# A change to a kernel

A Trainium2 kernel in raw Bass. Each change is traced through the code before it is run; then its result is given, and at the end why.

## The inputs

From the reference program:

~~~python
D_MODEL = 1024
BATCH = 1
SEQ = 256
DEPTH = 1
NSA_WIDTH = D_MODEL // 2
POOL_WIDTH = D_MODEL // 4
SGU_WIDTH = D_MODEL // 4
MIX_WIDTH = NSA_WIDTH + POOL_WIDTH + SGU_WIDTH
NSA_HEADS = 8
NSA_KV_GROUPS = 2
HEADS_PER_GROUP = NSA_HEADS // NSA_KV_GROUPS
HEAD_DIM = NSA_WIDTH // NSA_HEADS
KV_WIDTH = NSA_KV_GROUPS * HEAD_DIM
GATE_WIDTH = NSA_HEADS * 3
CMP_STRIDE = 16
CMP_LEN = 2 * CMP_STRIDE
CMP_HIDDEN = 2 * HEAD_DIM
SEL_BLOCK = 64
SEL_TOPK = 16
N_LOCAL_SEL = 2
SEL_RATIO = SEL_BLOCK // CMP_STRIDE
SEL_AGG = (1.0, 2.0, 2.0, 2.0, 1.0)
FORCE_SCORE = 1e9
WINDOW = 512
Q_BLOCK = 128
REL_BUCKETS = 32
REL_MAX_DIST = 1024
POOL_WINDOWS = (2, 4, 8, 16)
POOL_GROUPS = len(POOL_WINDOWS)
POOL_CH = POOL_WIDTH // POOL_GROUPS
SGU_GROUPS = 4
SGU_CH = SGU_WIDTH // SGU_GROUPS
SGU_CHUNK = 128
IN_WIDTHS = (NSA_WIDTH, KV_WIDTH, KV_WIDTH, KV_WIDTH, KV_WIDTH, KV_WIDTH, KV_WIDTH,
             GATE_WIDTH, POOL_WIDTH, SGU_WIDTH, SGU_WIDTH)
MEM_LEN = 256
def setup_inputs(seed=0):
    out = dict(first_inputs(seed))
    for name, value in second_inputs(seed + 1).items():
        if name != "x":
            out[name + "_2"] = value
    return out
def setup_inputs(seed=0):
    import zlib
    import numpy as np
    out = dict(_drawn_inputs(seed))
    spreads = {}
    factors = {'cmp_b1': 8.0,
     'cmp_b2': 8.0,
     'sgu_norm_b': 8.0,
     'conv_b': 6.864,
     'mlstm_head_norm_w_2': 7.432}
    for name, (base, spread) in spreads.items():
        noise = np.random.default_rng([zlib.crc32(name.encode()), seed]).standard_normal(out[name].shape)
        drawn = base * np.exp(spread * noise) if base else spread * noise
        out[name] = __import__('jax').numpy.asarray(drawn.astype(out[name].dtype))
    for name, factor in factors.items():
        out[name] = (out[name] * factor).astype(out[name].dtype)
    return out
~~~

## The kernel

This version passes the check below. Parts that the changes do not touch are left out, as marked.

~~~python
from contextlib import ExitStack
import concourse.bass as bass
from concourse import mybir
F32 = mybir.dt.float32
F32R = mybir.dt.float32r
ALU = mybir.AluOpType
ACT = mybir.ActivationFunctionType
AX = mybir.AxisListType
P = 128
S = 256
META = 16
T = META + S
D = 1024
KT = D // P
HEADS, GROUPS, HD = 8, 2, 64
NCMP = 15
CSTRIDE = 16
CMP_FIRST = P // CSTRIDE - 1
FFN_TILES = 22
E_TILES = 16
# ... lines 21 to 25 left out
STRIPS = 4
STRIP = P // STRIPS
SLOTS = 4
# ... lines 29 to 33 left out
CHUNK = {}
NCHUNKS = 0
for _name, _n in _LAYOUT:
    CHUNK[_name] = NCHUNKS
    NCHUNKS += _n
_TILES = dict(sgu_v=1, cmp=1, vsw=1, sgu_mix=1, pool_mix=2, mv=2, mv2=2, down=8, conv_out=8, lout=2)
TILE = {}
_t = 0
for _name, _n in _LAYOUT:
    TILE[_name] = _t
# ... lines 44 to 55 left out
NORM_X, NORM_MEM, NORM_MIX, NORM_X1, NORM_MEMOUT, NORM_X2, NORM_FFN, NORM_H0, NORM_H1, NORM_FINAL = range(10)
PRE_X, PRE_H1 = range(2)
RAW_X1, RAW_X2, RAW_H0, RAW_H1 = range(4)
ACT_MEM = 4
ACT_FFN = ACT_MEM + MEM_HEADS
# ... lines 61 to 67 stand in the diff
def span(k, w):
    return slice(k * w, (k + 1) * w) if isinstance(k, int) else bass.ds(k * w, w)
class Chain:
    def __init__(self, eng, sem):
        self.eng, self.sem, self.count = eng, sem, 0
        self.earlier = 0
    def begin_round(self, i, notes):
        self.earlier, self.body_end = notes * i, self.count + notes
    def end_rounds(self, rounds, notes):
        assert self.count == self.body_end
        self.earlier, self.count = 0, self.count + notes * (rounds - 1)
# ... lines 79 to 84 left out
    def link(self, ins):
        self.note(ins)
        self.wait()
def build(nc, weights, x_in, mem_in, meta_in, params, final_gain, rel_bias, onehot, out, bias_rows):
    with ExitStack() as ctx:
        def sb(name, shape, dt=F32):
            return ctx.enter_context(nc.sbuf_tensor(name, shape, dt))
        def sem(name):
            return ctx.enter_context(nc.semaphore(name))
# ... lines 94 to 96 left out
        w_hi = sb("w_hi", [P, SLOTS, D], F32R)
        w_lo = sb("w_lo", [P, SLOTS, D], F32R)
        XR = sb("XR", [P, KT, T])
        XH = sb("XH", [P, KT, T], F32R)
# ... lines 101 to 103 left out
        AH = sb("AH", [P, E_TILES * T], F32R)
        AL = sb("AL", [P, E_TILES * T], F32R)
        cst = sb("cst", [P, NCOLS])
        ident = sb("ident", [P, P])
        ones_d = sb("ones_d", [P, P])
# ... lines 109 to 111 left out
        SQ = sb("SQ", [P, KT, T])
        root = sb("root", [P, T // STRIPS])
        rstd = sb("rstd", [P, T])
        root_m = sb("root_m", [P, T])
        rstd_m = sb("rstd_m", [P, T])
        rb = sb("rb", [33, HEADS])
# ... lines 118 to 120 left out
        def col(name, i=0, w=1):
            return cst[:, COL[name] + i:COL[name] + i + w]
# ... lines 123 to 134 left out
        bias = ar(0, HEADS, S)
# ... lines 136 to 155 left out
        KTm = ar(8448, KT, S)
        VM = ar(0, KT, 2, P)
        hot = ar(10496, 512)
        vec = ar(11008, 512)
        stats = ar(11520, 2, 6)
        mv = ar(11532, 2, 2)
# ... lines 162 to 167 left out
        SS = sb("SS", [P, T])
        pick = sb("pick", [P, STRIPS])
        final_row = ar(3584, D)
        scaled = ar(0, 2, 512)
# ... lines 172 to 189 left out
        Ut = ar(1536, 2, S)
        cT = ar(0, T)
        CX = ar(512, T + 2)
        SZ = ar(1024, T)
        ZZ = ar(1536, T)
        Yc = ar(2048, T)
        Fc = ar(2560, T)
        rstd2 = ar(3072, T)
        lk = yv.rearrange("p (a b) -> p a b", a=KT)
        lq = sqv[:, 0:2048].rearrange("p (a b) -> p a b", a=KT)
# ... lines 200 to 222 left out
        ACC = [psum("acc0", 512), psum("acc1", 512)]
# ... lines 224 to 232 stand in the diff
            sem("rf_zero"), sem("sum_ready"), sem("cmp_hidden"), sem("cmp_copied"), sem("rest_pool"))
# ... lines 234 to 236 left out
        hi_ready, lo_ready, chunk_done = sem("hi_ready"), sem("lo_ready"), sem("chunk_done")
        evacuated = [sem("evacuated0"), sem("evacuated1")]
        consts_ready = sem("consts_ready")
# ... lines 240 to 246 stand in the diff
        mem_normed, mem_hi, mem_lo = sem("mem_normed"), sem("mem_hi"), sem("mem_lo")
        rstd_ready = sem("rstd_ready")
        y_ready, x_updated = sem("y_ready"), sem("x_updated")
        act_ready, act_hi, act_lo = sem("act_ready"), sem("act_hi"), sem("act_lo")
        bias_vec, bias_copied = sem("bias_vec"), sem("bias_copied")
# ... lines 252 to 276 left out
            [sem("final_ready0"), sem("final_ready1")])
# ... lines 278 to 283 stand in the diff
            eng.wait_ge(chunk_done, n + 1 + 4 * i)
        def freed(ins, t):
            ins.then_inc(evacuated[t % 2], 1)
        def wait_y(eng, update):
# ... lines 288 to 295 left out
        def raw_parts(lo):
            return (lambda k: XH[:, k, lo:T]), (lambda k: XL[:, k, lo:T])
        def l_in(part, lo):
            return lambda k: part[:, (8 + k) * T + lo:(9 + k) * T]
# ... lines 300 to 337 left out
        def _(pool):
            chain = Chain(pool, pool_steps)
            def sum_squares(ready, lo):
                ready(0)
                for m in range(1, KT - 1):
                    ready(m)
                    ins = nc.gpsimd.tensor_tensor(SS[:, lo:T], SQ[:, 0, lo:T] if m == 1 else SS[:, lo:T], SQ[:, m, lo:T], ALU.add)
# ... lines 345 to 354 stand in the diff
                    nc.gpsimd.tensor_tensor(l(k), SQ[:, k, lo:T], h(k).bitcast(F32), ALU.subtract).then_inc(rest_pool, 1)
            nc.gpsimd.memset(ones_d[:, :], 1.0 / D).then_inc(consts_ready, 1)
# ... lines 357 to 361 left out
            nc.gpsimd.affine_select(out=pick[:, :], in_=pick[:, :], compare_op=ALU.not_equal, fill=1.0, base=0,
                                    pattern=[[-STRIP, STRIPS]], channel_multiplier=1).then_inc(consts_ready, 1)
            nc.gpsimd.affine_select(out=ident[:, :], in_=ident[:, :], compare_op=ALU.not_equal, fill=1.0, base=0,
                                    pattern=[[-1, P]], channel_multiplier=1).then_inc(consts_ready, 1)
            nc.gpsimd.affine_select(out=sel[:, :, :], in_=sel[:, :, :], compare_op=ALU.not_equal, fill=1.0, base=0,
# ... lines 367 to 380 stand in the diff
            nc.gpsimd.memset(Sc[:, 0, :, CMP_FIRST:NCMP], MASKED).then_inc(sc_masked, 1)
# ... lines 382 to 407 left out
            for update, name in enumerate(("w_out", "mo", "down")):
                if name == "down":
                    def ffn_pool(p, i, hidden, rest):
# ... lines 411 to 414 left out
                        nc.gpsimd.tensor_tensor(rest, Ft[:, p % 2, :], hidden.bitcast(F32), ALU.subtract).then_inc(act_lo, 1)
                    with pool.Fori(0, 8) as i:
                        for p in (0, 1):
                            ffn_pool(p, i, a_hi(p + 2 * i), a_lo(p + 2 * i))
# ... lines 419 to 425 stand in the diff
            sum_squares(lambda m: pool.wait_ge(sq_ready, SQ_H1 + m + 1), 0)
            rest(PRE_H1, 0, l_in(AH, 0), l_in(AL, 0))
# ... lines 428 to 442 left out
        def _(act):
            chain = Chain(act, act_steps)
            def hi(n, i=0):
                act.wait_ge(weights_loaded[n % SLOTS], 16 * (n // SLOTS + 1) + 16 * i)
                if n >= SLOTS:
                    act.wait_ge(chunk_done, n - SLOTS + 1 + 4 * i)
                nc.scalar.activation(w_hi[:, n % SLOTS, :], raw[:, n % SLOTS, :], ACT.Copy).then_inc(hi_ready, 1)
            def ahead(n, i=0):
                if n + AHEAD < NCHUNKS:
# ... lines 452 to 479 stand in the diff
                if m == KT - 1:
                    wait_chunk(act, n)
                    nc.scalar.activation(SQ[:, m, META:T], acc(t)[:, 0:S], ACT.Square).then_inc(last_sq, 1)
# ... lines 483 to 498 left out
            for k in range(KT):
# ... lines 500 to 506 stand in the diff
                src = acc(t)[g * HD:(g + 1) * HD, 0:S]
                chain.note(nc.scalar.activation(KC2[0:HD, 0, g, :], src, ACT.Copy))
# ... lines 509 to 515 left out
            nc.scalar.activation(KTm[:, :, :], mem_raw, ACT.Square).then_inc(mem_sq, 1)
            ahead(CHUNK["vsw"])
# ... lines 518 to 525 stand in the diff
                n, t = CHUNK["q"] + j, TILE["q"] + j
                ahead(n)
# ... lines 528 to 533 stand in the diff
                    for r in range(4):
                        nc.scalar.activation(hc[:, :, r, 0:NCMP], OB[0][:, 0:32].rearrange("p (g c) -> p g c", g=2)[:, :, 0:NCMP],
                                             ACT.Gelu_apprx_tanh, bias=col("cmp_b1", 1)).then_inc(cmp_copied, 1)
# ... lines 537 to 612 left out
            def v_act(name, q):
                n, t = CHUNK[name] + 2 * q, TILE[name] + q
                wait_chunk(act, n + 1)
# ... lines 616 to 631 stand in the diff
# ... lines 632 to 670 left out
            for m in range(KT):
                n, t = CHUNK["mo"] + m, TILE["mo"] + m
# ... lines 673 to 687 stand in the diff
                    if hidden is not None:
                        (ffn_gelu, ffn_hidden)[v](p - 1, i, hidden)
# ... lines 690 to 703 left out
            for m in range(KT):
                n, t = CHUNK["down"] + 3 * m, TILE["down"] + m
                for c in range(3):
# ... lines 707 to 727 stand in the diff
# ... lines 728 to 730 left out
                nc.scalar.activation(XH[:, m, :], XR[:, m, :], ACT.Copy, scale=col("g_mlstm", m)).then_inc(raw_hi, 1)
# ... lines 732 to 813 left out
            for b in range(2):
                chain.link(square_half(2 + b))
                act.wait_ge(half_based, 1)
                nc.scalar.activation(small[:, 46 + b:47 + b], small[:, 42 + b:43 + b], ACT.Sqrt, bias=small[:, 44 + b:45 + b],
                                     scale=1.0 / D).then_inc(final_root, 1)
            for b in range(2):
                act.wait_ge(final_rstd, b + 1)
# ... lines 821 to 843 stand in the diff
                sum_strips(SS[:, T - w:T], w, True, False)
                last_ready()
                sum_strips(SQ[:, KT - 1, T - w:T], w, False, True).then_inc(stat_ready, 1)
            def stat_y(e, count):
                stat_sum(e, count, lambda: pe.wait_ge(last_sq, count), S)
# ... lines 849 to 861 stand in the diff
                    if between and j == KT // 2:
# ... lines 863 to 872 stand in the diff
# ... lines 873 to 886 left out
            def xh(k):
                return XH[:, k, META:T]
            def xl(k):
                return XL[:, k, META:T]
            def xha(k):
# ... lines 892 to 914 stand in the diff
                begin(n + 1, t, c == 0)
                o = acc(t)[0:64, 0:S].rearrange("p (r c) -> p r c", r=2)
                for k in range(KT):
                    j, cols = KT * c + k, slice(k * P, (k + 1) * P)
                    rows = slice(2048 + 64 * j, 2048 + 64 * (j + 1))
                    nc.tensor.matmul(o, AH[:, rows], slots(w_hi, n, cols), start=(j == 0), stop=False)
# ... lines 921 to 930 stand in the diff
                chunk(CHUNK["q"] + j, TILE["q"] + j, xh, xl, S)
# ... lines 932 to 941 left out
# ... lines 942 to 948 stand in the diff
# ... lines 949 to 1063 left out
            def raw_ready(u):
                return lambda k: pe.wait_ge(raw_lo, 8 * u + k + 1)
# ... lines 1066 to 1085 left out
            def m_pv(h):
# ... lines 1087 to 1091 left out
                for v in range(2):
                    for m in range(2):
# ... lines 1094 to 1104 stand in the diff
                    m_qk(1)
# ... lines 1106 to 1120 left out
            for m in range(KT):
                chunk(CHUNK["mo"] + m, TILE["mo"] + m, a_hi, a_lo, S,
                      ready=(lambda k: pe.wait_ge(act_lo, ACT_MEM + k // 2 + 1)) if m == 0 else None)
            stat_y(NORM_MEMOUT, 2)
# ... lines 1125 to 1139 stand in the diff
                          nk=min(8, FFN_TILES - 8 * c), total=FFN_TILES,
                          ready=(lambda k: pe.wait_ge(act_lo, ACT_FFN + k + 1)) if m == 0 else None)
            stat_y(NORM_FFN, 3)
# ... lines 1143 to 1157 stand in the diff
                          k0=8 * c, total=E_TILES, ready=(lambda k: pe.wait_ge(act_lo, ACT_CONV + k + 1)) if m == 0 else None)
            chunk(CHUNK["lgates"], TILE["lgates"], xha, xla, T, ready=raw_ready(RAW_H1))
            stat_sum(NORM_H1, 4, lambda: pe.wait_ge(sq_ready, SQ_H1 + KT), T)
# ... lines 1161 to 1167 stand in the diff
                        last = nc.tensor.transpose(OB[0][0:w, 4 * s:4 * s + 4], gA[0:LHEADS, lo:lo + w], ident[0:LHEADS, 0:LHEADS])
# ... lines 1169 to 1263 left out
        def _(dve):
# ... lines 1265 to 1270 left out
            def ahead(n, i=0):
                if n + AHEAD < NCHUNKS:
                    lo(n + AHEAD, i)
            def invert_root(e, w):
# ... lines 1275 to 1318 stand in the diff
            V.memset(rb[32:33, :], MASKED).then_inc(consts_ready, 1)
            V.memset(small[:, 158:159], EPS).then_inc(consts_ready, 1)
            lo(0)
# ... lines 1322 to 1328 stand in the diff
            ahead(CHUNK["kc"])
# ... lines 1330 to 1371 left out
# ... lines 1372 to 1382 stand in the diff
            dve.wait_ge(kc_zero, 1)
# ... lines 1384 to 1395 left out
            chain.wait()
# ... lines 1397 to 1402 stand in the diff
                if k < KT - 1:
# ... lines 1404 to 1538 left out
                V.tensor_tensor(a_lo(6 + j), vg[:, j, :], a_hi(6 + j).bitcast(F32), ALU.subtract).then_inc(mix_lo, 1)
# ... lines 1540 to 1550 stand in the diff
                V.tensor_reduce(small[:, 16 + 2 * h:18 + 2 * h], SC[:, (h % 2) * 512:(h % 2) * 512 + 512].rearrange("p (b m) -> p b m", b=2),
# ... lines 1552 to 1584 left out
            m_lo(3)
# ... lines 1586 to 1591 stand in the diff
            def ffn_dve(p, i, first=False):
                for v in range(2):
                    n, t = CHUNK["up"] + 2 * p + v, TILE["up"] + 2 * p + v
# ... lines 1595 to 1606 stand in the diff
                chain.link(V.scalar_tensor_tensor(out=dst[:, 1:S], in0=Ut[:, v, 0:S - 1], scalar=taps[:, span(p + 2 * i, 1), 4 * v + 1],
                                                  in1=dst[:, 1:S], op0=ALU.mult, op1=ALU.add))
                V.scalar_tensor_tensor(out=dst[:, 2:S], in0=Ut[:, v, 0:S - 2], scalar=taps[:, span(p + 2 * i, 1), 4 * v],
                                       in1=dst[:, 2:S], op0=ALU.mult, op1=ALU.add).then_inc(u_tapped, 1)
# ... lines 1611 to 1618 left out
            ffn_taps(FFN_TILES - 1, 1, 0)
# ... lines 1620 to 1658 stand in the diff
# ... lines 1659 to 1808 left out
    q, kc, vc, ks, vs, kw, vw, gt, pin, u, v = np.split(w, np.cumsum([512] + [128] * 6 + [24, 256, 256]), axis=1)
# ... lines 1810 to 1817 left out
    mv = lin(a["w_mv"][0])
    parts += lin(a["w_mk"][0]) + lin(a["w_out"][0]) + pairs_of("mv", mv[0:4]) + lin(a["w_mq"][0]) + pairs_of("mv2", mv[4:8])
    parts += lin(a["w_mo"][0])
    up = a["w_up"][0]
# ... lines 1822 to 1829 left out
    lq, lk, lv, lo, lz, lg = np.split(a["mlstm_in_w_2"][0], [1024, 2048, 4096, 6144, 8192], axis=1)
# ... lines 1831 to 1905 left out
~~~

## The check

Each version is built for the chip and then run in the instruction-level simulator with its race detector on. The run must end, and the outputs must be finite and agree with the reference within bounds. A version can fail by a data race, a semaphore race, a deadlock, NaN or inf, wrong values, a read of memory that it has not written, or a refusal by the build. The simulator fills memory that was never written with NaN and refuses most reads of bytes that still belong to an earlier tile. The race detector takes semaphore waits and drains, with what follows from them, as order. Queue order serves between TensorE's matmuls and transposes, except in the row-tile case below; on another engine it does not order a compute instruction's write after an earlier compute instruction's read, whatever the distance. It also counts as data races, when nothing orders them, two engines on one PSUM bank and 32-partition quadrant, reads included; two matmuls from different row tiles of one tiling mode into one bank and quadrant; and two Pool instructions in which different Q7 cores both read or both write the same 16 partitions, the cores being counted from each operand's start partition. A wait on an engine's compute instruction covers its earlier compute instructions. Most reads of SBUF or PSUM bytes last written under another tensor's name are refused, padding included.

## Change 1, to the kernel above

~~~diff
--- before.py
+++ after.py
@@ -61,7 +61,7 @@
 ACT_CONV = ACT_FFN + FFN_TILES
 ACT_LSTM = ACT_CONV + E_TILES
 SQ_H1, SQ_FINAL = 32, 40
-WARM, WARM_SPREAD = 7, 20
+WARM, WARM_SPREAD = 4, 10
 WARM_START, WARM_X = 10, 12
 L_KEYS = ((P, 0, 0), (P, P - META, S), (META, S - META, 2 * S - P + META))
 L_PROBS = 2 * S - P + 2 * META
@@ -224,9 +224,10 @@
         SC = psum("scores", 1024)
         PTB = psum("turned", 1024)
         OB = [psum("outs0", 512), psum("outs1", 512)]
-        spread_at = P
         def spread(w):
-            return OB[1][:, spread_at:spread_at + w]
+            return OB[0][:, 0:w]
+        def spread_mem():
+            return PTB[:, 512:512 + S]
         x_loaded = [sem("x_loaded0"), sem("x_loaded1")]
         meta_loaded, mem_loaded, params_loaded, gains_loaded = sem("meta_loaded"), sem("mem_loaded"), sem("params_loaded"), sem("gains_loaded")
         rf_zero, sum_ready, cmp_hidden, cmp_copied, rest_pool = (
@@ -240,7 +241,7 @@
         sgu_masked = sem("sgu_masked")
         sq_ready, stat_ready, root_ready = sem("sq_ready"), sem("stat_ready"), sem("root_ready")
         inverted, rstd_spread = sem("inverted"), sem("rstd_spread")
-        mem_sq, last_sq, mem_summed, pair_summed, l_summed = sem("mem_sq"), sem("last_sq"), sem("mem_summed"), sem("pair_summed"), sem("l_summed")
+        mem_sq, last_sq, l_summed, mem_rstd = sem("mem_sq"), sem("last_sq"), sem("l_summed"), sem("mem_rstd")
         raw_hi, raw_lo, squared_rstd, u_tapped = sem("raw_hi"), sem("raw_lo"), sem("squared_rstd"), sem("u_tapped")
         c_conv, c_scaled = sem("c_conv"), sem("c_scaled")
         normed, normed_hi, normed_lo = sem("normed"), sem("normed_hi"), sem("normed_lo")
@@ -278,6 +279,12 @@
         vec_steps, act_steps, pool_steps = sem("vec_steps"), sem("act_steps"), sem("pool_steps")
         def acc(t):
             return ACC[t % 2]
+        def wide_acc(name, r, w):
+            return acc(TILE[name] + r)[:, 0:w] if r < 2 else SC[:, (r - 2) * 512:(r - 2) * 512 + w]
+        def up_acc(r):
+            return wide_acc("up", r, S)
+        def conv_acc(r):
+            return wide_acc("conv_in", r, T)
         def wait_evacuated(eng, t, i=0):
             eng.wait_ge(evacuated[t % 2], t // 2 + 1 + 2 * i)
         def wait_chunk(eng, n, i=0):
@@ -345,10 +352,6 @@
                     if m < KT - 2:
                         chain.link(ins)
                 ins.then_inc(sum_ready, 1)
-            def sum_pairs(count, lo):
-                for k in range(0, KT, 2):
-                    pool.wait_ge(sq_ready, 8 * count + k + 2)
-                    nc.gpsimd.tensor_tensor(SQ[:, k, lo:T], SQ[:, k, lo:T], SQ[:, k + 1, lo:T], ALU.add).then_inc(pair_summed, 1)
             def rest(pre, lo, h, l):
                 for k in range(1, KT, 2):
                     pool.wait_ge(normed_hi, 8 * pre + k + 1)
@@ -367,14 +370,6 @@
                                     pattern=[[-1, LHEADS], [0, P]], channel_multiplier=1).then_inc(consts_ready, 1)
             pool.wait_ge(consts_ready, 8)
             nc.gpsimd.memset(AR[:, 2048:3072], 0.0).then_inc(rf_zero, 1)
-            sum_pairs(0, META)
-            rest(PRE_X, META, *raw_parts(META))
-            pool.wait_ge(mem_sq, 1)
-            for half in (4, 2, 1):
-                ins = nc.gpsimd.tensor_tensor(KTm[:, 0:half, :], KTm[:, 0:half, :], KTm[:, half:2 * half, :], ALU.add)
-                if half > 1:
-                    chain.link(ins)
-            ins.then_inc(mem_summed, 1)
             nc.gpsimd.memset(hc[:, :, :, :], 0.0).then_inc(hc_zero, 1)
             nc.gpsimd.memset(VX[:, :, :, :], 0.0).then_inc(vx_zero, 1)
             nc.gpsimd.memset(kcmp[:, :, :, :], 0.0).then_inc(kc_zero, 1)
@@ -419,7 +414,6 @@
                     for p in range(16, FFN_TILES):
                         ffn_pool(p, 0, ffn_hi(p), ffn_lo(p))
                 sum_squares(lambda m: wait_evacuated(pool, TILE[name] + m), META)
-                sum_pairs(update + 1, 0 if name == "down" else META)
             with pool.Fori(0, E_TILES) as i:
                 pool.wait_ge(c_conv, i + 1)
                 nc.gpsimd.tensor_tensor(Yc, Yc, rstd[:, :], ALU.mult).then_inc(c_scaled, 1)
@@ -452,28 +446,25 @@
                     hi(n + AHEAD, i)
             def load_root():
                 nc.scalar.activation(small[:, 157:158], eps_col, ACT.Sqrt)
-            def take_root(e, w, loaded=False):
+            def take_root(e, w, loaded=False, stat=OB[1]):
                 if not loaded:
                     load_root()
                 act.wait_ge(stat_ready, e + 1)
-                nc.scalar.activation(root[:, 0:w // STRIPS], OB[1][:, 0:w // STRIPS], ACT.Sqrt, bias=eps_col).then_inc(root_ready, 1)
+                nc.scalar.activation(root[:, 0:w // STRIPS], stat[:, 0:w // STRIPS], ACT.Sqrt, bias=eps_col).then_inc(root_ready, 1)
             def keep_rstd(e, w):
-                act.wait_ge(rstd_spread, max(e, 1))
+                act.wait_ge(rstd_spread, e + 1)
                 nc.scalar.activation(rstd[:, T - w:T], spread(w), ACT.Copy).then_inc(rstd_ready, 1)
             def to_hi(pre, lo, dst, k):
                 act.wait_ge(normed, 8 * pre + k + 1)
                 nc.scalar.activation(dst(k), SQ[:, k, lo:T], ACT.Copy).then_inc(normed_hi, 1)
-            def wait_x(update, k):
-                act.wait_ge(x_updated, KT // 2 * update + k // 2 + 1)
-            def raw_to_hi(lo, u, gain):
-                dst = raw_parts(lo)[0]
-                for k in range(KT):
-                    wait_x(u, k)
-                    nc.scalar.activation(dst(k), XR[:, k, lo:T], ACT.Copy, scale=col(gain, k)).then_inc(raw_hi, 1)
-            def square_x(lo, update):
+            def to_hi_and_square(lo, u, gain, fill=None):
                 for k in range(0, KT, 2):
-                    wait_x(update, k + 1)
+                    act.wait_ge(x_updated, KT // 2 * u + k // 2 + 1)
+                    for j in (k, k + 1):
+                        nc.scalar.activation(XH[:, j, lo:T], XR[:, j, lo:T], ACT.Copy, scale=col(gain, j)).then_inc(raw_hi, 1)
                     nc.scalar.activation(SQ[:, k:k + 2, lo:T], XR[:, k:k + 2, lo:T], ACT.Square).then_inc(sq_ready, 2)
+                    if fill:
+                        fill(k // 2)
             def to_y(t, m, gain, n):
                 if m == KT // 2:
                     load_root()
@@ -500,7 +491,7 @@
                 to_hi(PRE_X, META, raw_parts(META)[0], k)
             hi(3)
             act.wait_ge(bias_vec, 1)
-            nc.scalar.activation(vec[0:HEADS, :], OB[0][0:HEADS, :], ACT.Copy).then_inc(bias_copied, 1)
+            nc.scalar.activation(vec[0:HEADS, :], PTB[0:HEADS, 512:1024], ACT.Copy).then_inc(bias_copied, 1)
             n, t = CHUNK["kc"], TILE["kc"]
             wait_chunk(act, n)
             for g in range(GROUPS):
@@ -518,8 +509,7 @@
             ahead(CHUNK["vsw"] + 1)
             ahead(CHUNK["ks"])
             ahead(CHUNK["kw"])
-            act.wait_ge(stat_ready, NORM_MEM + 1)
-            nc.scalar.activation(root_m[:, 0:S], PTB[:, 0:S], ACT.Sqrt, bias=eps_col).then_inc(root_ready, 1)
+            take_root(NORM_MEM, S, loaded=True, stat=PTB)
             for c in range(4):
                 ahead(CHUNK["cmp"] + c)
             for j in range(4):
@@ -528,6 +518,8 @@
                 wait_chunk(act, n)
                 freed(nc.scalar.mul(qT[:, j, :], acc(t)[:, 0:S], HD ** -0.5), t)
                 if j == 0:
+                    act.wait_ge(rstd_spread, NORM_MEM + 1)
+                    nc.scalar.activation(rstd_m[:, 0:S], spread_mem(), ACT.Copy).then_inc(mem_rstd, 1)
                     act.wait_ge(cmp_hidden, 1)
                     nc.scalar.activation(hk, OB[1][:, 0:32], ACT.Gelu_apprx_tanh, bias=col("cmp_b1", 0)).then_inc(cmp_copied, 1)
                     act.wait_ge(hc_zero, 1)
@@ -616,16 +608,18 @@
                 h = q + (2 if name == "mv2" else 0)
                 freed(nc.scalar.activation(VM[:, 2 * h:2 * h + 2, :, :].rearrange("p r b c -> p b r c"),
                                            acc(t)[:, :].rearrange("p (b r c) -> p b r c", b=2, r=2), ACT.Copy), t)
+            take_root(NORM_MIX, S, loaded=True)
             ahead(CHUNK["mv"])
-            take_root(NORM_MIX, S, loaded=True)
-            ahead(CHUNK["mv"] + 1)
-            raw_to_hi(META, RAW_X1, "g_mem_pre")
-            v_act("mv", 0)
+            def mv_fill(q):
+                if q == 1:
+                    ahead(CHUNK["mv"] + 1)
+                if q == 2:
+                    v_act("mv", 0)
+            to_hi_and_square(META, 0, "g_mem_pre", mv_fill)
             ahead(CHUNK["mv"] + 2)
-            square_x(META, 0)
+            take_root(NORM_X1, S, loaded=True)
             v_act("mv", 1)
             ahead(CHUNK["mv"] + 3)
-            take_root(NORM_X1, S)
             keep_rstd(NORM_X1, S)
             def m_exp(h):
                 act.wait_ge(m_max, h + 1)
@@ -673,15 +667,17 @@
                 ahead(n)
                 to_y(t, m, "g_mem_post", n)
             take_root(NORM_MEMOUT, S, loaded=True)
-            raw_to_hi(META, RAW_X2, "g_ffn_pre")
-            square_x(META, 1)
-            take_root(NORM_X2, S)
+            ahead(CHUNK["up"])
+            to_hi_and_square(META, 1, "g_ffn_pre")
+            ahead(CHUNK["up"] + 1)
+            take_root(NORM_X2, S, loaded=True)
             keep_rstd(NORM_X2, S)
             taps = col("ffn_conv", 0, 176).rearrange("p (a b) -> p a b", b=8)
             def ffn_act(p, i, hidden):
                 for v in range(2):
                     n, t = CHUNK["up"] + 2 * p + v, TILE["up"] + 2 * p + v
-                    ahead(n, i)
+                    if hidden is not None:
+                        ahead(n, i)
                     wait_evacuated(act, t, i)
                     nc.scalar.activation((Gt, Vt)[v][:, p % 2, :], Ut[:, v, :], ACT.Identity, bias=taps[:, span(p + 2 * i, 1), 4 * v + 3],
                                          scale=taps[:, span(p + 2 * i, 1), 4 * v + 2]).then_inc(f_init, 1)
@@ -707,21 +703,23 @@
                     ahead(n + c)
                 to_y(t, m, "g_ffn_post", n + 2)
             take_root(NORM_FFN, S, loaded=True)
+            ahead(CHUNK["conv_in"])
             act.wait_ge(meta_loaded, 16)
-            raw_to_hi(0, RAW_H0, "g_conv")
-            square_x(0, 2)
-            take_root(NORM_H0, T)
+            to_hi_and_square(0, 2, "g_conv")
+            ahead(CHUNK["conv_in"] + 1)
+            take_root(NORM_H0, T, loaded=True)
             keep_rstd(NORM_H0, T)
-            def conv_act(i):
+            def conv_act(i, first=False):
                 n, t = CHUNK["conv_in"], TILE["conv_in"]
-                for c in range(3):
+                for c in range(2 if first else 0, 3):
                     ahead(n + c, i)
                 wait_evacuated(act, t + 2, i)
                 nc.scalar.activation(SZ, ZZ, ACT.Sigmoid).then_inc(c_sig, 1)
                 ahead(n + 3, i)
                 wait_evacuated(act, t + 3, i)
                 nc.scalar.activation(a_hi(i, T), Fc, ACT.Copy).then_inc(act_hi, 1)
-            with act.Fori(0, E_TILES) as i:
+            conv_act(0, first=True)
+            with act.Fori(1, E_TILES) as i:
                 conv_act(i)
             for m in range(KT):
                 n, t = CHUNK["conv_out"] + 2 * m, TILE["conv_out"] + m
@@ -821,23 +819,25 @@
                 nc.scalar.activation(final[:, b, 0:512], scaled[:, b, :], ACT.Copy, scale=small[:, 48 + b:49 + b]).then_inc(final_ready[b], 1)
         @block.tensor
         def _(pe):
-            def sum_strips(src, w, start, stop):
+            def sum_strips(src, w, start, stop, bank=OB[1]):
                 w //= STRIPS
                 for r in range(STRIPS):
-                    last = nc.tensor.matmul(OB[1][r * STRIP:(r + 1) * STRIP, 0:w], ones_d[:, 0:STRIP], src[:, r * w:(r + 1) * w],
+                    last = nc.tensor.matmul(bank[r * STRIP:(r + 1) * STRIP, 0:w], ones_d[:, 0:STRIP], src[:, r * w:(r + 1) * w],
                                             start=start, stop=stop)
                 return last
-            def spread_rstd(e, w):
-                pe.wait_ge(inverted, max(e, 1))
+            def spread_rstd(e, w, dst=None):
+                pe.wait_ge(inverted, e + 1)
+                dst = spread(w) if dst is None else dst
                 w //= STRIPS
                 for r in range(STRIPS):
-                    last = nc.tensor.matmul(OB[1][:, spread_at + r * w:spread_at + (r + 1) * w], pick[:, r:r + 1].to_broadcast([P, P]),
+                    last = nc.tensor.matmul(dst[:, span(r, w)], pick[:, r:r + 1].to_broadcast([P, P]),
                                             root[:, 0:w], start=True, stop=True)
                 last.then_inc(rstd_spread, 1)
             def stat_x(e, count, w):
-                for k in range(0, KT, 2):
-                    pe.wait_ge(pair_summed, 4 * count + k // 2 + 1)
-                    last = sum_strips(SQ[:, k, T - w:T], w, k == 0, k == KT - 2)
+                for k in range(KT):
+                    if k % 2 == 0:
+                        pe.wait_ge(sq_ready, KT * count + k + 2)
+                    last = sum_strips(SQ[:, k, T - w:T], w, k == 0, k == KT - 1)
                 last.then_inc(stat_ready, 1)
             def stat_sum(e, count, last_ready, w):
                 pe.wait_ge(sum_ready, count)
@@ -849,13 +849,28 @@
             def keep_warm(products):
                 for _ in range(products):
                     nc.tensor.matmul(SC[:, 0:P], ones_d[:, :], ident[:, :], start=True, stop=True)
-            def begin(n, t, first, i=0):
+            def begin(n, t, first, i=0, depth=2):
                 pe.wait_ge(lo_ready, n + 1 + 4 * i)
                 if first and t >= 2:
-                    pe.wait_ge(evacuated[t % 2], t // 2 + 2 * i)
-            def chunk(n, t, xh, xl, w, i=0, k0=0, nk=KT, total=KT, ready=None, order=None, between=None):
-                begin(n, t, k0 == 0, i)
+                    pe.wait_ge(evacuated[t % 2], t // 2 - depth // 2 + 1 + 2 * i)
+            def three(o, n, j, h, l, start, stop):
                 s = n % SLOTS
+                wh, wl = w_hi[:, s, j * P:(j + 1) * P], w_lo[:, s, j * P:(j + 1) * P]
+                nc.tensor.matmul(o, wh, h, start=start, stop=False)
+                nc.tensor.matmul(o, wh, l, start=False, stop=False)
+                return nc.tensor.matmul(o, wl, h, start=False, stop=stop)
+            def side_by_side(n, t, o, xh, xl, ready):
+                for c in range(2):
+                    begin(n + c, t + c, True)
+                for k in range(KT):
+                    ready(k)
+                    for c in range(2):
+                        last = three(o(c), n + c, k, xh(k), xl(k), k == 0, k == KT - 1)
+                        if k == KT - 1:
+                            last.then_inc(chunk_done, 1)
+            def chunk(n, t, xh, xl, w, i=0, k0=0, nk=KT, total=KT, ready=None, order=None, between=None, o=None, depth=2):
+                begin(n, t, k0 == 0, i, depth)
+                o = acc(t)[:, 0:w] if o is None else o
                 order = order or range(k0, k0 + nk)
                 for k in order:
                     j = k - k0
@@ -863,10 +878,7 @@
                         between()
                     if ready:
                         ready(k)
-                    wh, wl = w_hi[:, s, j * P:(j + 1) * P], w_lo[:, s, j * P:(j + 1) * P]
-                    nc.tensor.matmul(acc(t)[:, 0:w], wh, xh(k), start=(k0 == 0 and k == order[0]), stop=False)
-                    nc.tensor.matmul(acc(t)[:, 0:w], wh, xl(k), start=False, stop=False)
-                    last = nc.tensor.matmul(acc(t)[:, 0:w], wl, xh(k), start=False, stop=(k0 + nk == total and k == order[-1]))
+                    last = three(o, n, j, xh(k), xl(k), k0 == 0 and k == order[0], k0 + nk == total and k == order[-1])
                 last.then_inc(chunk_done, 1)
             def slots(part, n, cols):
                 a, b = sorted((n % SLOTS, (n + 1) % SLOTS))
@@ -892,23 +904,30 @@
                 return XH[:, k, :]
             def xla(k):
                 return XL[:, k, :]
-            def pre_ready(pre):
-                return lambda k: pe.wait_ge((normed_lo, rest_pool)[k % 2], 4 * pre + k // 2 + 1)
+            def x_ready(k):
+                pe.wait_ge(normed_lo, k + 1)
+            def h1_ready(k):
+                if k % 2 == 0:
+                    pe.wait_ge(normed_lo, KT + k // 2 + 1)
+                else:
+                    pe.wait_ge(rest_pool, k // 2 + 1)
             pe.wait_ge(consts_ready, 8)
             keep_warm(WARM_START)
             stat_x(NORM_X, 0, S)
             pe.wait_ge(rel_loaded, 32)
-            nc.tensor.matmul(OB[0][0:HEADS, :], rb[:, :], hot[0:33, :], start=True, stop=True).then_inc(bias_vec, 1)
+            nc.tensor.matmul(PTB[0:HEADS, 512:1024], rb[:, :], hot[0:33, :], start=True, stop=True).then_inc(bias_vec, 1)
             keep_warm(WARM_X)
             spread_rstd(NORM_X, S)
             keep_warm(WARM_X)
-            chunk(CHUNK["kc"], TILE["kc"], xh, xl, S, ready=pre_ready(PRE_X))
+            chunk(CHUNK["kc"], TILE["kc"], xh, xl, S, ready=x_ready)
             chunk(CHUNK["vc"], TILE["vc"], xh, xl, S)
             pair_tokens(CHUNK["vsw"], TILE["vsw"], xh, xl)
             chunk(CHUNK["ks"], TILE["ks"], xh, xl, S)
             chunk(CHUNK["kw"], TILE["kw"], xh, xl, S)
-            pe.wait_ge(mem_summed, 1)
-            nc.tensor.matmul(PTB[:, 0:S], ones_d[:, :], KTm[:, 0, :], start=True, stop=True).then_inc(stat_ready, 1)
+            pe.wait_ge(mem_sq, 1)
+            for k in range(KT):
+                last = sum_strips(KTm[:, k, :], S, k == 0, k == KT - 1, PTB)
+            last.then_inc(stat_ready, 1)
             pe.wait_ge(cmp_in, 2)
             for c in range(2):
                 n, t = CHUNK["cmp"] + 2 * c, TILE["cmp"]
@@ -921,10 +940,10 @@
                     nc.tensor.matmul(o, AL[:, rows], slots(w_hi, n, cols), start=False, stop=False)
                     last = nc.tensor.matmul(o, AH[:, rows], slots(w_lo, n, cols), start=False, stop=(j == 15))
                 last.then_inc(chunk_done, 2)
-            chunk(CHUNK["q"], TILE["q"], xh, xl, S)
+            pe.wait_ge(bias_copied, 1)
+            chunk(CHUNK["q"], TILE["q"], xh, xl, S, between=lambda: spread_rstd(NORM_MEM, S, spread_mem()))
             wait_evacuated(pe, TILE["cmp"])
             pe.wait_ge(root_ready, 1)
-            pe.wait_ge(bias_copied, 1)
             nc.tensor.transpose(OB[1][:, 0:32], ch[0:32, 0:P], ident[0:32, 0:32])
             nc.tensor.transpose(OB[0][:, 0:32], ch[32:64, P:S], ident[32:64, 32:64]).then_inc(cmp_hidden, 1)
             for j in range(1, 3):
@@ -942,7 +961,7 @@
             chunk(CHUNK["q"] + 3, TILE["q"] + 3, xh, xl, S)
             chunk(CHUNK["gates"], TILE["gates"], xh, xl, S)
             pe.wait_ge(cmp_kv, 2)
-            pe.wait_ge(root_ready, 2)
+            pe.wait_ge(mem_rstd, 1)
             for j in range(4):
                 wait_evacuated(pe, TILE["q"] + j)
                 for b in range(2):
@@ -1094,11 +1113,10 @@
                         last = nc.tensor.matmul(OB[h % 2][:, v * S:(v + 1) * S], VM[:, 2 * h + v, m, :], PTm[:, h % 2, m, :],
                                                 start=(m == 0), stop=(m == 1))
                 last.then_inc(m_outs, 1)
+            stat_x(NORM_X1, 1, S)
             for m in range(KT):
                 chunk(CHUNK["mq"] + m, TILE["mq"] + m, xh, xl, S, ready=raw_ready(RAW_X1) if m == 0 else None,
-                      between=(lambda: spread_rstd(NORM_X1, S)) if m == 1 else None)
-                if m == 0:
-                    stat_x(NORM_X1, 1, S)
+                      between=(lambda: spread_rstd(NORM_X1, S)) if m == 0 else None)
                 if m == 2:
                     m_qk(0)
                 if m == 4:
@@ -1125,15 +1143,14 @@
             keep_warm(WARM)
             spread_rstd(NORM_MEMOUT, S)
             keep_warm(WARM_SPREAD)
-            def ffn_pe(i, first=False):
+            def ffn_pe(i, r, between=None):
+                chunk(CHUNK["up"] + r, TILE["up"] + r, xh, xl, S, i=i, o=up_acc(r), depth=4, between=between)
+            side_by_side(CHUNK["up"], TILE["up"], up_acc, xh, xl, raw_ready(RAW_X2))
+            ffn_pe(0, 2, lambda: stat_x(NORM_X2, 2, S))
+            ffn_pe(0, 3, lambda: spread_rstd(NORM_X2, S))
+            with pe.Fori(1, FFN_TILES // 2) as i:
                 for r in range(4):
-                    chunk(CHUNK["up"] + r, TILE["up"] + r, xh, xl, S, i=i, ready=raw_ready(RAW_X2) if first and r == 0 else None,
-                          between=(lambda: spread_rstd(NORM_X2, S)) if first and r == 1 else None)
-                    if first and r == 0:
-                        stat_x(NORM_X2, 2, S)
-            ffn_pe(0, True)
-            with pe.Fori(1, FFN_TILES // 2) as i:
-                ffn_pe(i)
+                    ffn_pe(i, r)
             for m in range(KT):
                 for c in range(3):
                     chunk(CHUNK["down"] + 3 * m + c, TILE["down"] + m, ffn_hi, ffn_lo, S, k0=8 * c,
@@ -1143,15 +1160,14 @@
             keep_warm(WARM)
             spread_rstd(NORM_FFN, S)
             keep_warm(WARM_SPREAD)
-            def conv_pe(i, first=False):
+            def conv_pe(i, r, between=None):
+                chunk(CHUNK["conv_in"] + r, TILE["conv_in"] + r, xha, xla, T, i=i, o=conv_acc(r), depth=4, between=between)
+            side_by_side(CHUNK["conv_in"], TILE["conv_in"], conv_acc, xha, xla, raw_ready(RAW_H0))
+            conv_pe(0, 2, lambda: stat_x(NORM_H0, 3, T))
+            conv_pe(0, 3, lambda: spread_rstd(NORM_H0, T))
+            with pe.Fori(1, E_TILES) as i:
                 for r in range(4):
-                    chunk(CHUNK["conv_in"] + r, TILE["conv_in"] + r, xha, xla, T, i=i, ready=raw_ready(RAW_H0) if first and r == 0 else None,
-                          between=(lambda: spread_rstd(NORM_H0, T)) if first and r == 1 else None)
-                    if first and r == 0:
-                        stat_x(NORM_H0, 3, T)
-            conv_pe(0, True)
-            with pe.Fori(1, E_TILES) as i:
-                conv_pe(i)
+                    conv_pe(i, r)
             for m in range(KT):
                 for c in range(2):
                     chunk(CHUNK["conv_out"] + 2 * m + c, TILE["conv_out"] + m, lambda k: a_hi(k, T), lambda k: a_lo(k, T), T,
@@ -1161,7 +1177,7 @@
             for m in range(KT):
                 chunk(CHUNK["lk"] + m, TILE["lk"] + m, xha, xla, T, between=(lambda: spread_rstd(NORM_H1, T)) if m == 0 else None)
             for m in range(KT):
-                chunk(CHUNK["lq"] + m, TILE["lq"] + m, l_in(AH, META), l_in(AL, META), S, ready=pre_ready(PRE_H1) if m == 0 else None)
+                chunk(CHUNK["lq"] + m, TILE["lq"] + m, l_in(AH, META), l_in(AL, META), S, ready=h1_ready if m == 0 else None)
                 if m == 5:
                     pe.wait_ge(g_rows, 3)
                     for s, (lo, w) in enumerate(((0, P), (P, P), (2 * P, META))):
@@ -1275,44 +1291,40 @@
                 dve.wait_ge(root_ready, e + 1)
                 V.reciprocal(root[:, 0:w // STRIPS], root[:, 0:w // STRIPS]).then_inc(inverted, 1)
             def wait_spread(e):
-                dve.wait_ge(rstd_spread, max(e, 1))
+                dve.wait_ge(rstd_spread, e + 1)
             def apply_norm(pre, gain, a, r, h, l, k):
                 if k < KT:
                     V.scalar_tensor_tensor(out=SQ[:, k, a:T], in0=XR[:, k, a:T], scalar=col(gain, k), in1=r,
                                            op0=ALU.mult, op1=ALU.mult).then_inc(normed, 1)
                 k -= 2
-                if k >= 0 and k % 2 == 0:
+                if k >= 0 and (pre == PRE_X or k % 2 == 0):
                     dve.wait_ge(normed_hi, 8 * pre + k + 1)
                     V.tensor_tensor(l(k), SQ[:, k, a:T], h(k).bitcast(F32), ALU.subtract).then_inc(normed_lo, 1)
             def raw_rest(u, gain, a, k):
                 dve.wait_ge(raw_hi, 8 * u + k + 1)
                 V.scalar_tensor_tensor(out=XL[:, k, a:T], in0=XR[:, k, a:T], scalar=col(gain, k),
                                        in1=XH[:, k, a:T].bitcast(F32), op0=ALU.mult, op1=ALU.subtract).then_inc(raw_lo, 1)
-            def post_norm(e, update, gain, a, between=None):
+            def post_norm(e, update, gain, a, first=None, between=None):
                 invert_root(e, S)
+                if first:
+                    first()
                 wait_y(dve, update)
                 wait_spread(e)
                 scaled = chain.count
                 def scale(k):
                     chain.note(V.tensor_tensor(Y[:, k:k + 2, META:T], Y[:, k:k + 2, META:T],
                                                spread(S).unsqueeze(1).to_broadcast([P, 2, S]), ALU.mult))
-                def rest(k):
-                    raw_rest(update, gain, a, k)
-                    raw_rest(update, gain, a, k + 1)
                 scale(0)
-                scale(2)
                 add(0, update, scaled)
-                scale(4)
-                add(2, update, scaled)
-                rest(0)
-                scale(6)
-                add(4, update, scaled)
-                rest(2)
-                add(6, update, scaled)
+                for k in range(2, KT, 2):
+                    scale(k)
+                    raw_rest(update, gain, a, k - 2)
+                    raw_rest(update, gain, a, k - 1)
+                    add(k, update, scaled)
                 if between:
                     between()
-                rest(4)
-                rest(6)
+                raw_rest(update, gain, a, KT - 2)
+                raw_rest(update, gain, a, KT - 1)
             def add(k, update, scaled):
                 dve.wait_ge(vec_steps, scaled + k // 2 + 1)
                 V.tensor_tensor(XR[:, k:k + 2, META:T], XR[:, k:k + 2, META:T], Y[:, k:k + 2, META:T], ALU.add).then_inc(x_updated, 1)
@@ -1322,7 +1334,7 @@
             dve.wait_ge(gains_loaded, 16)
             invert_root(NORM_X, S)
             wait_spread(NORM_X)
-            for k in range(KT + 1):
+            for k in range(KT + 2):
                 apply_norm(PRE_X, "g_mix_pre", META, spread(S), *raw_parts(META), k)
             lo(1)
             lo(2)
@@ -1372,11 +1384,10 @@
             ahead(n)
             ahead(n + 1)
             ahead(n + 2)
+            invert_root(NORM_MEM, S)
             wait_chunk(dve, n + 3)
             freed(V.tensor_copy(ch[0:64, :], acc(t)[0:64, 0:S]), t)
             ahead(n + 3)
-            dve.wait_ge(root_ready, 2)
-            chain.link(V.reciprocal(rstd_m[:, 0:S], root_m[:, 0:S]))
             for j in range(2):
                 ahead(CHUNK["q"] + j)
             dve.wait_ge(cmp_out, 1)
@@ -1397,6 +1408,7 @@
             last.then_inc(cmp_kv, 2)
             ahead(CHUNK["q"] + 2)
             ahead(CHUNK["q"] + 3)
+            dve.wait_ge(mem_rstd, 1)
             for k in range(KT):
                 last = V.scalar_tensor_tensor(out=mem_raw[:, k, :], in0=mem_raw[:, k, :], scalar=col("g_mem_kv", k),
                                               in1=rstd_m[:, 0:S], op0=ALU.mult, op1=ALU.mult)
@@ -1540,11 +1552,10 @@
             out_lo(3)
             for m in range(KT):
                 ahead(CHUNK["w_out"] + m)
-            ahead(CHUNK["mv"])
-            post_norm(NORM_MIX, 0, "g_mem_pre", META, lambda: ahead(CHUNK["mv"] + 1))
-            for c in range(2, 4):
-                ahead(CHUNK["mv"] + c)
+            post_norm(NORM_MIX, 0, "g_mem_pre", META, lambda: ahead(CHUNK["mv"]), lambda: ahead(CHUNK["mv"] + 1))
+            ahead(CHUNK["mv"] + 2)
             invert_root(NORM_X1, S)
+            ahead(CHUNK["mv"] + 3)
             wait_rstd(dve, NORM_X1)
             def m_maximum(h):
                 dve.wait_ge(m_scores, h + 1)
@@ -1586,6 +1597,8 @@
             for m in range(KT):
                 ahead(CHUNK["mo"] + m)
             post_norm(NORM_MEMOUT, 1, "g_ffn_pre", META)
+            ahead(CHUNK["up"])
+            ahead(CHUNK["up"] + 1)
             invert_root(NORM_X2, S)
             wait_rstd(dve, NORM_X2)
             taps = col("ffn_conv", 0, 176).rearrange("p (a b) -> p a b", b=8)
@@ -1595,12 +1608,13 @@
                     wait_chunk(dve, n, i)
                     if not first:
                         dve.wait_ge(u_tapped, 2 * p + v - 1 + 4 * i)
-                    freed(V.tensor_tensor(Ut[:, v, :], acc(t)[:, 0:S], rstd[:, META:T], ALU.mult), t)
+                    freed(V.tensor_tensor(Ut[:, v, :], up_acc((2 * p + v) % 4), rstd[:, META:T], ALU.mult), t)
                     if v:
                         ffn_taps(p, 0, i)
                     elif not first:
                         ffn_taps(p - 1, 1, i)
-                    ahead(n, i)
+                    if not first:
+                        ahead(n, i)
             def ffn_taps(p, v, i):
                 dst = (Gt, Vt)[v][:, p % 2, :]
                 dve.wait_ge(f_init, 2 * p + v + 1 + 4 * i)
@@ -1620,39 +1634,45 @@
             for c in range(24):
                 ahead(CHUNK["down"] + c)
             post_norm(NORM_FFN, 2, "g_conv", 0)
+            ahead(CHUNK["conv_in"])
+            ahead(CHUNK["conv_in"] + 1)
             invert_root(NORM_H0, T)
             wait_rstd(dve, NORM_H0)
             V.tensor_tensor(rstd2, rstd[:, :], rstd[:, :], ALU.mult).then_inc(squared_rstd, 1)
             ctaps = col("conv_taps", 0, 48).rearrange("p (a b) -> p a b", b=3)
             chain.link(V.memset(CX[:, 0:2], 0.0))
             base_hi = ACT_CONV
-            def conv_dve(i):
+            def conv_dve(i, first=False):
                 n, t = CHUNK["conv_in"], TILE["conv_in"]
                 wait_chunk(dve, n, i)
-                freed(V.tensor_tensor(cT, acc(t)[:, 0:T], rstd2, ALU.mult), t)
-                ahead(n, i)
+                freed(V.tensor_tensor(cT, conv_acc(0), rstd2, ALU.mult), t)
+                if not first:
+                    ahead(n, i)
                 wait_chunk(dve, n + 1, i)
                 wait_evacuated(dve, t, i)
-                freed(V.tensor_tensor(CX[:, 2:T + 2], acc(t + 1)[:, 0:T], cT, ALU.mult), t + 1)
+                freed(V.tensor_tensor(CX[:, 2:T + 2], conv_acc(1), cT, ALU.mult), t + 1)
                 wait_evacuated(dve, t + 1, i)
                 chain.link(V.tensor_scalar(Yc, CX[:, 2:T + 2], ctaps[:, span(i, 1), 2], None, ALU.mult))
                 chain.link(V.scalar_tensor_tensor(out=Yc, in0=CX[:, 1:T + 1], scalar=ctaps[:, span(i, 1), 1], in1=Yc, op0=ALU.mult, op1=ALU.add))
                 V.scalar_tensor_tensor(out=Yc, in0=CX[:, 0:T], scalar=ctaps[:, span(i, 1), 0], in1=Yc, op0=ALU.mult, op1=ALU.add).then_inc(c_conv, 1)
-                ahead(n + 1, i)
+                if not first:
+                    ahead(n + 1, i)
                 wait_chunk(dve, n + 2, i)
-                freed(V.tensor_tensor(ZZ, acc(t + 2)[:, 0:T], rstd[:, :], ALU.mult), t + 2)
+                freed(V.tensor_tensor(ZZ, conv_acc(2), rstd[:, :], ALU.mult), t + 2)
                 ahead(n + 2, i)
                 dve.wait_ge(c_sig, 1 + i)
                 chain.link(V.tensor_tensor(ZZ, ZZ, SZ, ALU.mult))
                 dve.wait_ge(c_scaled, 1 + i)
                 chain.link(V.tensor_tensor(Yc, Yc, ZZ, ALU.mult))
                 wait_chunk(dve, n + 3, i)
-                freed(V.tensor_tensor(Fc, acc(t + 3)[:, 0:T], Yc, ALU.mult), t + 3)
+                freed(V.tensor_tensor(Fc, conv_acc(3), Yc, ALU.mult), t + 3)
                 ahead(n + 3, i)
                 dve.wait_ge(act_hi, base_hi + 1 + i)
                 V.tensor_tensor(a_lo(i, T), Fc, a_hi(i, T).bitcast(F32), ALU.subtract).then_inc(act_lo, 1)
             dve.wait_ge(squared_rstd, 1)
-            with dve.Fori(0, E_TILES) as i:
+            conv_dve(0, first=True)
+            chain.count -= 4
+            with dve.Fori(1, E_TILES) as i:
                 chain.begin_round(i, 4)
                 conv_dve(i)
             chain.end_rounds(E_TILES, 4)
~~~

### Trace

1. Hunks in order.
 - `WARM`, `WARM_SPREAD` fall.
 - `spread` moves from OB[1] columns 128 on to OB[0] columns 0 on. `spread_mem` is PTB bank 1.
 - `mem_summed`, `pair_summed` go; `mem_rstd` comes.
 - `wide_acc`, `up_acc`, `conv_acc` put tiles r=2,3 in the two SC banks.
 - Pool loses `sum_pairs`, `rest(PRE_X)` and the memory sum.
 - ACT: `take_root` gains `stat`, the memory root becomes strips, `keep_rstd` waits e+1, `to_hi_and_square` fuses two loops, the `ahead` calls move, and conv round 0 is peeled.
 - PE: strip sums of all eight SQ tiles, the bias product in PTB bank 1, `side_by_side`, `depth=4`.
 - DVE: `post_norm` is interleaved, all PRE_X remainders are on DVE, conv round 0 is peeled.

2. Semaphore numbering. `inverted` and `rstd_spread` now wait e+1. NORM_MEM formerly had neither increment, hence `max(e, 1)`. Now `invert_root(NORM_MEM, S)` and `spread_rstd(NORM_MEM, ...)` supply number 2, so MIX is 3, X1 4 and so on. `rest_pool` counts only H1, and `h1_ready` waits k//2+1. `normed_lo` gives 8 from PRE_X (`range(KT + 2)`, k-2 reaching 7), and `h1_ready` waits KT+k//2+1. Both agree.

3. Statistics from SQ. `stat_x` waits `KT * count + k + 2`. The fused loop increments by 2 per pair, giving 16, 24, 32 for X1, X2, H0, and `SQ_H1` is 32. Each strip writes its own 32-partition quadrant of OB[1]; `start` holds only at k=0. The PSUM page of the Trainium skill clears `has_written` by bank and quadrant, so the four groups do not cut each other. Could SQ be overwritten while PE reads it? After X1 the next squares come from `to_y`, behind "mo" chunk completions, which cover the earlier PE reads. For PRE_X, `apply_norm` waits on the spread, which follows the PE statistic.

4. The memory norm. ACT squares into KTm, `mem_sq` reaches 1, and PE reads KTm in strips into PTB bank 0. `take_root(NORM_MEM, ..., stat=PTB)` overwrites `root`, which PE read in `spread_rstd(NORM_X)`. Its `stat_ready` 2 comes from a later PE instruction and so covers that read. DVE inverts in place, and PE spreads at k=4 of chunk q after `inverted` 2. PTB bank 1 still held the bias product, but `pe.wait_ge(bias_copied, 1)` now stands before that chunk. ACT copies into `rstd_m`; DVE waits `mem_rstd`. PE waits `mem_rstd` where it formerly waited `root_ready` 2, so later PTB writes follow the copy.
 Does it lock? DVE reaches `invert_root(NORM_MEM)` before waiting for cmp chunk n+3, and its preceding `ahead(n + 2)` concerns the weights of q's second chunk. PE gives the statistic before cmp, and ACT takes the root before the cmp aheads. No cycle appears.

5. OB[0] as spread bank. After NORM_X, DVE reads it in `apply_norm`; the transpose into OB[0] comes after the kc chunk, whose `x_ready` reaches `normed_lo` 8, covering all `normed` instructions. Each later spread waits for an `inverted` that DVE issues after finishing the preceding `post_norm`. `m_pv` uses OB[h % 2] after probabilities from ACT, which follow `keep_rstd(NORM_X1)`. For H1, the gate transpose overwrites OB[0] columns 0 to 11 at lq m=5. The m=0 waits on `normed_lo` cover any DVE reads of it. Any ACT copy of that spread is in left-out lines. The lk and gate tiles were made from un-normalised XH, so their consumers need rstd before PE can pass their evacuation. No contrary line is visible.

6. `post_norm`. The order is scale(0), add(0), then for k=2: scale(2), raw_rest(0), raw_rest(1), add(2). Could raw_rest(0) wait for ever? ACT needs `x_updated` KT//2*u+1, already given by add(0). It then gives `raw_hi` twice and squares. `add` waits `scaled + k // 2 + 1`, matching one note per scale. XR read by raw_rest is ordered through `x_updated` to `raw_hi`.

7. The weight ring near mv. AHEAD is in left-out lines; the argument takes it below SLOTS=4, say 3. DVE's `first` requires ACT's `ahead(mv)`, which follows only `take_root(NORM_MIX)`. ACT's q=1 `ahead(mv+1)` may wait for chunk mv. That chunk uses weights staged ahead and does not need the last X1 pairs. `v_act` at q=2 is likewise behind PE work that the fused loop does not feed. PE then reaches `stat_x(NORM_X1)`, and ACT reaches `take_root` before `v_act("mv", 1)`; mq m=0 needs only mv tile 0 freed. Its k=4 spread needs the DVE inversion, which follows ahead(mv+2). That closes.

8. FFN start. `side_by_side` opens groups in ACC's two different banks and waits for mo tiles 6 and 7 by depth 2. ACT `ahead(up + 1)` then may wait for chunk up, which needs raw_lo 16. DVE has done all raw_rest before its own `ahead(up + 1)`. PE holds up+2 staged from mo, runs `stat_x` at k=4, then up+3, staged by `ahead(up)`, with the spread at k=4. ACT takes the root before any up evacuation. The first `ffn_dve` and ACT pair skip the two aheads already made, so nothing is staged twice.

9. Depth 4. With t=TILE+r, PE waits `t // 2 - 1 + 2 * i`. At i=1, r=0 that is t//2+1, exactly tile 0 of the preceding round. At r=2 it is (t+2)//2+1, again the tile in the same bank. At i=10 the pattern holds. The first down tile waits with depth 2 for up tile 42, which covers the older tile 40 in its ACC bank. The later `keep_warm` writes SC after down tiles 0 and 1 have waited for tiles 42 and 43. SC bank 0 (r=2) and bank 1 (r=3) are disjoint, and 272 fp32 fits 512.

10. Conv peel. `conv_dve(0)` makes four links, then `chain.count -= 4`. `begin_round(1, 4)` sets earlier 4 and body_end count+4, so the first link waits base+5. The last round, i=15, has earlier 60 and ends at base+64. `end_rounds(16, 4)` adds 60 to base+4, the same. `span(0, 1)` takes the int branch. First trips skip aheads n and n+1 on both engines and keep n+2, n+3; later trips keep all four. Pool's loop still meets `c_conv` 1 to 16.

11. Pool's removed waits. The memsets of hc, VX, kcmp and Sc now run much earlier, without `mem_sq` or the pair sums in front. Do any alias bytes in use at the start? Their layouts are left out. They cannot sit in the live KTm range, since the earlier order already zeroed them before PE's read of KTm was forced. An overlap with `hot` or `vec` is not excluded by printed lines, but none shows one. SS reuse stays ordered, because each `sum_squares` waits on evacuations, or for H1 on `sq_ready`, that follow the previous PE statistic.

12. Weighing. The riskiest new access is the SC accumulation of r=2,3, closed by `t // 2 - depth // 2 + 1 + 2 * i`. Next is PTB bank 1, closed by `bias_copied` and `mem_rstd`. The unseen aliases of the earlier memsets remain a modest doubt, and a failure there would be a data race. No fault is established, so the forecast is a pass.

Verdict before the run: it passes the check (chance of passing: 74 in 100).

### Result

The version passed the check. It also gave the right result on a Trainium2 chip.

## Why change 1 passed

A near version failed with a data race:

~~~text
PsumBankConflict: PSUM bank conflict (core 0): PE WRITE(outs1) and the earlier DVE READ(outs1) both use PSUM bank 7, partitions 0-31, and nothing orders them: the earlier instruction is DVE instruction #236 and engine PE is only synchronized with DVE instructions through #227.
Prior Instruction I-8047 : DVE TensorTensor out=[dt.float32@Y_set+1648:[[2176, 128], [272, 2], [1, 256]]] in=[dt.float32@Y_set+1648:[[2176, 128], [272, 2], [1, 256]], dt.float32@outs1_set+128:[[512, 128], [0, 2], [1, 256]]] op=AluOpType.mult  update:S[vec_steps]++1
[cut]
~~~

From that version to this one (the hunks that bear on the fault; 4 others are left out):

~~~diff
--- before.py
+++ after.py
@@ -225,7 +225,8 @@
         PTB = psum("turned", 1024)
         OB = [psum("outs0", 512), psum("outs1", 512)]
-        spread_at = P
-        def spread(w, bank=OB[1]):
-            return bank[:, spread_at:spread_at + w]
+        def spread(w):
+            return OB[0][:, 0:w]
+        def spread_mem():
+            return PTB[:, 512:512 + S]
         x_loaded = [sem("x_loaded0"), sem("x_loaded1")]
         meta_loaded, mem_loaded, params_loaded, gains_loaded = sem("meta_loaded"), sem("mem_loaded"), sem("params_loaded"), sem("gains_loaded")
@@ -823,9 +826,10 @@
                                             start=start, stop=stop)
                 return last
-            def spread_rstd(e, w, bank=OB[1]):
+            def spread_rstd(e, w, dst=None):
                 pe.wait_ge(inverted, e + 1)
+                dst = spread(w) if dst is None else dst
                 w //= STRIPS
                 for r in range(STRIPS):
-                    last = nc.tensor.matmul(bank[:, spread_at + r * w:spread_at + (r + 1) * w], pick[:, r:r + 1].to_broadcast([P, P]),
+                    last = nc.tensor.matmul(dst[:, span(r, w)], pick[:, r:r + 1].to_broadcast([P, P]),
                                             root[:, 0:w], start=True, stop=True)
                 last.then_inc(rstd_spread, 1)
@@ -912,5 +916,5 @@
             stat_x(NORM_X, 0, S)
             pe.wait_ge(rel_loaded, 32)
-            nc.tensor.matmul(OB[0][0:HEADS, :], rb[:, :], hot[0:33, :], start=True, stop=True).then_inc(bias_vec, 1)
+            nc.tensor.matmul(PTB[0:HEADS, 512:1024], rb[:, :], hot[0:33, :], start=True, stop=True).then_inc(bias_vec, 1)
             keep_warm(WARM_X)
             spread_rstd(NORM_X, S)
~~~

The place most easily broken is `stat_x(NORM_X1, 1, S)`, now issued before the "mq" chunks. Its first strip sum writes OB[1] once `sq_ready` reaches 10. In `to_hi_and_square` that needs only the first `x_updated` of the update, from `add(0, ...)`; `scale(2)`, `scale(4)` and `scale(6)` still read `spread(S)` afterwards. The line that keeps this right is `return OB[0][:, 0:w]`: DVE reads one bank while PE writes another.

The near version had `spread(w, bank=OB[1])`. Its message names a DVE multiply reading `outs1_set+128` with output offset 1648 = 6*272 + 16, which is `scale(6)`. PE wrote the same bank 7, synchronized only through #227 against #236. The PE instruction is cut from the message; it is likely a strip sum of X1. At X2 and H0, `side_by_side` first waits for all eight `raw_lo` of the update, the last of which follow `scale(6)`.

In the kernel before the change, OB[1] held both safely because `stat_x` followed mq chunk 0 with its `raw_ready(RAW_X1)`.

The deciding rule is one engine per bank and quadrant at a time, from the message and the PSUM page; disjoint columns do not help. The bias product moved to PTB, leaving OB[0] free for the first spread.

The trace in hindsight. The forecast was right, but no step decided it on the real hazard. Step 3 tested `stat_x` for SQ and accumulation bits, step 5 tested reuse of OB[0]; neither set the strip sums in OB[1] against DVE's spread reads, and step 12 ranked SC and PTB first.

Step 11 is false in its reason for "They cannot sit in the live KTm range": the halving left only `KTm[:, 0, :]` and `KTm[:, 1, :]` in use when the old memsets ran, whereas PE now reads all eight tiles. The old order excludes overlap with those two tiles only.

Steps 7 and 8 rested on a guessed AHEAD of 3, and step 11 on left-out layouts. The pass settles, for the simulator, the doubts about aliases and H1's left-out reader; the chip run gave right results.

To carry over. When a statistic is issued earlier, check that the PSUM bank it writes is not the one still being read by the normalisation that produces its inputs, since a wait on the first pair does not cover the later pairs' reads.
